# A change to a kernel

A Trainium2 kernel in raw Bass. Each change is traced through the code before it is run; then its result is given, and at the end why.

## The inputs

From the reference program:

~~~python
D_MODEL = 1024
BATCH = 1
SEQ = 512
DEPTH = 1
MIX_WIDTH = D_MODEL
MLSTM_WIDTH = MIX_WIDTH // 2
ATTN_WIDTH = MIX_WIDTH - MLSTM_WIDTH
MLSTM_HEADS = 4
MLSTM_HEAD_DIM = MLSTM_WIDTH // MLSTM_HEADS
MLSTM_QKV_BLOCK = 4
MLSTM_CONV = 5
MLSTM_CHUNK = 64
ATTN_HEAD_DIM = 64
ATTN_HEADS = ATTN_WIDTH // ATTN_HEAD_DIM
DILATED_PATTERNS = ((128, 1), (512, 4), (2048, 16))
ATTN_BLOCK = 64
REL_BUCKETS = 32
REL_MAX_DIST = 1024
N_EXPERTS = 16
EC_CAPACITY_FACTOR = 2
D_FF_EXPERT = 2 * D_MODEL
NORM_EPS = 1e-6
N_MOD = 6
PROJ_WIDTHS = (MLSTM_WIDTH, MLSTM_WIDTH, MLSTM_HEADS, MLSTM_HEADS, MLSTM_HEADS, MLSTM_HEADS,
               ATTN_WIDTH, ATTN_WIDTH, ATTN_WIDTH)
PROJ_TOTAL = sum(PROJ_WIDTHS)
DEPTH_2 = 2
N_META = 16
CHUNK = 128
PAD = (-N_META) % CHUNK
RET_HEADS = 4
RET_DK = 48
RET_DV = 96
RET_QK = RET_HEADS * RET_DK
RET_W = RET_HEADS * RET_DV
POOL_WINDOWS = (2, 4, 8, 16)
POOL_GROUP = 64
POOL_W = len(POOL_WINDOWS) * POOL_GROUP
FOX_HEADS = 6
FOX_DH = 64
def setup_inputs(seed=0):
    out = dict(first_inputs(seed))
    for name, value in second_inputs(seed + 1).items():
        if name != "x":
            out[name + "_2"] = value
    return out
def setup_inputs(seed=0):
    import zlib
    import numpy as np
    out = dict(_drawn_inputs(seed))
    spreads = {}
    factors = {'b_ada': 2.781,
     'norm1_g': 7.167,
     'conv_b': 5.921,
     'b_igate': 8.0,
     'mlstm_norm_g': 8.0,
     'mlstm_skip': 8.0,
     'q_norm_g': 8.0,
     'k_norm_g': 8.0,
     'rel_bias': 4.047,
     'norm2_g': 7.776,
     'b_router': 8.0,
     'ln_emb_g_2': 5.21,
     'ln_emb_b_2': 5.007,
     'ret_gn_g_2': 8.0,
     'ln1_g_2': 3.84,
     'ln1_b_2': 3.758,
     'ln2_g_2': 4.111,
     'ln2_b_2': 3.891}
    for name, (base, spread) in spreads.items():
        noise = np.random.default_rng([zlib.crc32(name.encode()), seed]).standard_normal(out[name].shape)
        drawn = base * np.exp(spread * noise) if base else spread * noise
        out[name] = jnp.asarray(drawn.astype(out[name].dtype))
    for name, factor in factors.items():
        out[name] = (out[name] * factor).astype(out[name].dtype)
    return out
~~~

## The kernel

This version passes the check below. Parts that the changes do not touch are left out, as marked.

~~~python
import math
from contextlib import ExitStack
import numpy as np
import concourse.bass as bass
from concourse import mybir
F32 = mybir.dt.float32
FR = mybir.dt.float32r
ALU = mybir.AluOpType
ACT = mybir.ActivationFunctionType
AX_X = mybir.AxisListType.X
P = 128
S = 512
D = 1024
KC = D // P
TT = S // P
SLOT = 4096
NSLOT = 6
MH, MD = 4, 128
GATE_AT, GATE_W = (0, 64), 104
AH, AD = 8, 64
TAPS = 5
NE, CAP, DFE = 16, 64, 2048
# ... lines 23 to 26 left out
GROUP = 37
# ... lines 28 to 30 left out
META = 16
L2 = S + META
LAYERS = 2
RH, RK, RV = 4, 48, 96
FH, FD = 6, 64
# ... lines 36 to 44 left out
class Plan:
    def __init__(self, stages, base=0):
        self.first, self.size, self.base, self.total = {}, {}, base, 0
        self.start = base
        for name, n in stages:
            assert name not in self.first
            self.first[name], self.size[name] = self.total, n
            self.total += n
    def layer(self, l):
        p = Plan([], self.base)
        p.first, p.size, p.total = self.first, self.size, self.total
        p.start = l * self.total + self.base
        return p
    def count(self, stage, i=None):
        return self.start + (self.first[stage] + (self.size[stage] if i is None else i + 1))
    def claim(self, pe, banks, freed, stage, i):
        n = self.first[stage] + i
        if self.base or n >= len(banks):
            pe.wait_ge(freed, self.start + (n + 1 - len(banks)))
        return banks[(n + (self.start if self.base else 0)) % len(banks)]
    def take(self, eng, banks, filled, stage, i):
        n = self.first[stage] + i
        eng.wait_ge(filled, self.start + (n + 1))
        return banks[(n + (self.start if self.base else 0)) % len(banks)]
def program(nc, a, out):
    with ExitStack() as ctx:
# ... lines 71 to 74 left out
        vpsum = ctx.enter_context(nc.psum_tensor("vpsum", [P, 4, 512], F32))
# ... lines 76 to 91 left out
        HR = 2 * KC * L2 + P - META
# ... lines 93 to 144 left out
        negc = share(1056, L2, rows=FH)
# ... lines 146 to 150 left out
        ident = sb("ident", [P, P])
# ... lines 152 to 195 left out
        v_filled, v_freed = sem("v_filled"), sem("v_freed")
        a_filled, a_freed = sem("a_filled"), sem("a_freed")
# ... lines 198 to 220 left out
        Q_W, K_W, V_W, XM_W, O_W = range(5)
# ... lines 222 to 229 left out
        SLOT_OF = {name: place % NSLOT for name, place, _ in LOADS}
# ... lines 231 to 316 left out
        def rows528(start, n, of=body):
# ... lines 318 to 322 left out
        H, h_hi, h_lo = rows528(0, KC), rows528(4224, KC, stream_r), rows528(0, KC, stream_r)
# ... lines 324 to 329 left out
        mixT, mix_lo, mix_hi = rows528(ML0, KC), rows528(ML0 - HR, KC, work_r), rows528(MH0 - HR, KC, work_r)
# ... lines 331 to 334 left out
        otok, sgr = tokens(T0 + 5888, RH * RV), rows528(T0 + 7808, 3)
        groups20 = body[:, T0 + 5888:T0 + 7808].rearrange("p (g v) -> p g v", v=RV)
        VF_W = FH * FD + FH
        vf, cbb = tokens(T0 + 9392, VF_W), rows528(T0 + 11342, 2)
        qf, kf = rows528(T0, 3), rows528(T0 + 1584, 3)
# ... lines 340 to 349 left out
        opart = rows528(C0, 6)
# ... lines 351 to 353 left out
        colsL = sb("colsL", [P, GROUP])
        GN, PS, LN1G, LN1B, LN2G, LN2B = 0, 3, 5, 13, 21, 29
# ... lines 356 to 362 left out
        vpair = [vpsum[:, 2 * i:2 * i + 2, :] for i in range(2)]
        apair = [apsum[:, 2 * i:2 * i + 2, :] for i in range(2)]
        def flat(b):
            return b.rearrange("p a x -> p (a x)")
        def halves(x):
            return x.rearrange("p (a x) -> p a x", a=2)
        HW = L2 // 2
        def cols(x, whole):
            return x[:, 0:S] if whole else halves(x)
# ... lines 372 to 381 stand in the diff
        def part_columns(x, k, whole):
# ... lines 383 to 396 stand in the diff
        VF = Plan([("out", 2 * TT)], base=VL.layer(LAYERS).start)
        VS = 258
        in_units = [*([("w_in_2", RK * (RH * k + h), 64, 0) for h in range(RH)] for k in range(2)),
                    [("w_in_2", 384, 192, 0), ("w_in_2", 2176, 66, 0)], [("w_in_2", 576, 192, 0), ("w_in_2", 2242, 66, 0)],
                    [("w_in_2", 2308, VS, 0)], [("w_in_2", 768, 256, 0)], [("w_in_2", 1024, 256, 0)], [("w_in_2", 1280, 128, 0), ("w_in_2", 2048, 128, 0)],
                    [("w_in_2", 1792, 256, 0)], [("w_in_2", 1408, 256, 0)], [("w_in_2", 1664, 128, 0)]]
        in_used = [(AL, "rawq", 1), (VL, "rawk", 1), (AL, "vab", 4), (AL, "vab", 4), (AL, "vc", 4), (AL, "gr1", 0), (AL, "u", 0),
                   (AL, "kf", 0), (AL, "kf", 2), (VL, "qf", 1), (VL, "qfl", 0)]
        G_U, K_U2, Q_U2, OP_U = 5, 7, 9, len(in_units)
        KEY_PAIRS = (2, 0, 1)
        UNITS = in_units + [[("w_out_2", 256 * i, 256, 0)] for i in range(4)]
        USED = in_used + [(VL, "op", 2 * i + 1) for i in range(4)]
        FFN_U, DOWN_U = [], []
        for g in range(2):
            FFN_U.append(len(UNITS))
            UNITS += [[("w_ffn1_2", P * (HALF_F * g + i), P, 0), ("w_ffn3_2", P * (HALF_F * g + i), P, 0)] for i in range(HALF_F)]
            USED += [(VL, f"fu{g}", i) for i in range(HALF_F)]
            DOWN_U.append(len(UNITS))
            UNITS += [[("w_ffn2_2", P * m, P, HALF_F * P * g)] for m in range(KC)]
            USED += [(VL, f"dn{g}", m) for m in range(KC)]
        LU = len(UNITS)
# ... lines 418 to 424 left out
        def unit_part(l, n, high, of=wring_r):
            words = unit_rows(n) * sum(cols for _, _, cols, _ in UNITS[n])
            return of[:, unit_slot(l, n), HALF2 * high:HALF2 * high + words]
        def unit_view(l, n, high, of=wring_r):
            return unit_part(l, n, high, of).rearrange("p (c n) -> p c n", c=unit_rows(n))
        loaded2 = [sem(f"loaded2_{i}") for i in range(NSLOT2)]
        const2_in, meta_in, pw_in, par_done = sem("const2_in"), sem("meta_in"), sem("pw_in"), sem("par_done")
# ... lines 432 to 434 left out
        o_rms, o_normed = sem("o_rms"), sem("o_normed")
        f_ln, pooled = sem("f_ln"), sem("pooled")
# ... lines 437 to 443 left out
        part_filled, part_freed, part_set = sem("part_filled"), sem("part_freed"), sem("part_set")
# ... lines 445 to 455 left out
        def _(sp):
# ... lines 457 to 484 left out
            def layer_unit(l, n):
                slot, at = unit_slot(l, n), 0
# ... lines 487 to 491 left out
                else:
                    before = l * LU + n - NSLOT2
                    plan, stage, i = USED[before % LU]
# ... lines 495 to 511 left out
        def _(pool):
# ... lines 513 to 529 left out
            for k in range(2):
                for q in range(2):
                    for d in range(2):
                        at = GATE_AT[k] + 32 * q + 4 * d
# ... lines 534 to 571 left out
            def output_part(h):
                i, k = h // 4, h % 2
                at, words = SLOT_OF[f"out{i}"], slice(2048 * k, 2048 * k + 2048)
# ... lines 575 to 635 left out
            for l in range(LAYERS):
                for g in range(4):
# ... lines 638 to 641 left out
                    pool.dma_start(pwL[r:r + 64, g // 2, r:r + 64],
                                   bass.AP(a["pool_w_2"].tensor, offset, [[64, 64], [1, 64]])).then_inc(pw_in, 16)
                VLl, ALl = VL.layer(l), AL.layer(l)
                pool.wait_ge(a_filled, ALl.count("ro3"))
                link(pool.memset(upad[:, :, 0:PADW], 0.0))
                pool.wait_ge(a_freed, ALl.count("u"))
                def mean(rows, c, s, last=False):
# ... lines 649 to 651 left out
                    if last:
                        minus.then_inc(pooled, 1)
# ... lines 654 to 656 left out
                link(pool.tensor_tensor(sumA[:, :, 1:W_], upad[:, :, 1:W_], upad[:, :, 0:W_ - 1], ALU.add))
                link(pool.tensor_tensor(sumB[high, 3:W_], sumA[high, 0, 3:W_], sumA[high, 0, 1:W_ - 2], ALU.add))
                mean(low, 0, sumA[:, 0, :])
                mean(high, 0, sumB)
                link(pool.tensor_tensor(sumB[:, 3:W_], sumA[:, 1, 3:W_], sumA[:, 1, 1:W_ - 2], ALU.add))
                link(pool.tensor_tensor(sumA[:, 1, 7:W_], sumB[:, 7:W_], sumB[:, 3:W_ - 4], ALU.add))
                link(pool.tensor_tensor(sumB[high, 15:W_], sumA[high, 1, 15:W_], sumA[high, 1, 7:W_ - 8], ALU.add))
# ... lines 664 to 672 stand in the diff
                    pieces = [slice(512 * j, 512 * j + 512) for j in range(4)]
                    for piece in pieces:
                        cut = pool.tensor_copy(unit_part(l, n, True)[:, piece].bitcast(FR), unit_part(l, n, False, wring)[:, piece])
                    cut.then_inc(w_high, 1)
                    pool.wait_ge(w_high, LU * l + n + 1)
# ... lines 678 to 683 stand in the diff
                    pool.dma_start(decay, a["const_decay"]).then_inc(const2_in, 16)
                    pool.dma_start(cosT, a["const_cos"]).then_inc(const2_in, 16)
                    pool.dma_start(sinT, a["const_sin"]).then_inc(const2_in, 16)
        @block.scalar
        def _(act):
# ... lines 689 to 698 left out
            def take(stage, i=0):
                return A.take(act, abank, a_filled, stage, i)
# ... lines 701 to 705 left out
            act.activation(rms1[:], take("ms1p")[:, :], ACT.Copy).then_inc(a_freed, 1)
            b = take("ms1")
            act.activation(rms1[:], b[:, :], ACT.Sqrt, bias=eps1[:, 0:1], scale=1.0 / D).then_inc(a_freed, 1)
            def input_high(i):
                at = SLOT_OF[f"in{i}"]
                act.wait_ge(loaded[at], 16 * NTH[f"in{i}"])
                if HIGH_FREE[i] is not None:
                    act.wait_ge(*HIGH_FREE[i])
                act.activation(ring_r[:, HIGH_SLOT[i], :].bitcast(FR), ring[:, at, :], ACT.Copy).then_inc(in_high, 1)
# ... lines 715 to 769 left out
            for u in range(AU + 1):
# ... lines 771 to 775 left out
                if u < AU:
                    for e in range(2):
                        act.wait_ge(v_freed, V.count(f"logits{u}", e))
                        x, at = weight[:, u % 3, e, :], 2 * (u % 2) + e
# ... lines 780 to 786 left out
            for c in range(2 * MH):
                b = take("qkm", c)
                act.activation((qm if c < MH else km)[:, c % MH, :], b[:, :], ACT.Copy,
                               scale=1.0 if c < MH else 1.0 / math.sqrt(MD)).then_inc(a_freed, 1)
# ... lines 791 to 910 left out
            for l in range(LAYERS):
                VLl, ALl = VL.layer(l), AL.layer(l)
                def take(stage, i=0):
                    return ALl.take(act, apair, a_filled, stage, i)
                def mix_high(c):
                    act.activation(mix_hi[:, c, :].bitcast(FR), mixT[:, c, :], ACT.Copy).then_inc(m_high, 1)
                weights_high(l, 3)
                for j in range(4):
                    b, freed = (take("rawq", j), a_freed) if j < 2 else (VLl.take(act, vpair, v_filled, "rawk", j - 2), v_freed)
                    act.activation(halves(raw[j // 2][:, j % 2, :]), b[:, :, 0:HW], ACT.Copy).then_inc(freed, 1)
                weights_high(l, 4)
                for t in range(5):
                    b = take("vab", t)
                    act.activation(vr[:, t, :].rearrange("p (a c) -> p a c", a=2), b[:, :, 0:192], ACT.Copy)
                    act.activation(vf[:, t, 0:132].rearrange("p (a c) -> p a c", a=2), b[:, :, 192:VS], ACT.Copy).then_inc(a_freed, 1)
                    if t == 1:
                        weights_high(l, 5)
                for t in range(5):
                    act.activation(vf[:, t, 132:VF_W], take("vc", t)[:, 0, 0:VS], ACT.Copy).then_inc(a_freed, 1)
# ... lines 930 to 937 left out
                def gate_rows(h):
                    act.activation(halves(sgr[:, h, :]), take(f"gr{h}")[:, :, 0:HW], ACT.Silu).then_inc(a_freed, 1)
                def retained_out(h):
                    b = flat(take(f"ro{h}"))
                    act.activation(otok[:, 0:TT, RV * h:RV * h + RV], b[:, 0:TT * RV].rearrange("p (t v) -> p t v", t=TT), ACT.Copy)
                    act.activation(otok[0:META, TT, RV * h:RV * h + RV], b[0:META, TT * RV:5 * RV], ACT.Copy).then_inc(a_freed, 1)
# ... lines 944 to 952 left out
                for i in range(2):
                    b = take("u", i)
                    act.activation(upad[:, i, 2 * META:2 * META + HW], b[:, 0, 0:HW], ACT.Copy)
# ... lines 956 to 985 stand in the diff
                        for e in range(2):
                            act.wait_ge(turn_filled[e], n + 1)
                            dst = fprobT[e][:, P * i:P * i + 3 * P * i + P].rearrange("p (t x) -> p t x", x=P)[:, 0::3, :] if i else \
                                fprobT[e][:, 0:P].rearrange("p (t x) -> p t x", x=P)
                            act.activation(dst, abank[e][:, 0:P * (i + 1)].rearrange("p (t x) -> p t x", x=P), ACT.Copy).then_inc(turn_freed[e], 1)
                    m = metas_before(l, u)
                    w = P if i < TT else META
                    act.wait_ge(turnM_filled, m + 1)
                    for e in range(2):
                        last = act.activation(metaT[e][0:META, P * i:P * i + w], abank[2][0:META, P * e:P * e + w], ACT.Copy)
                    last.then_inc(turnM_freed, 1)
                def heads_out(pr):
                    act.wait_ge(fo_filled, FP * l + pr + 1)
                    act.activation(mix_hi[:, 5 + pr, 0:S].bitcast(FR), abank[3][:, :], ACT.Copy).then_inc(m_high, 1)
# ... lines 1000 to 1006 stand in the diff
                    for e in range(2):
                        act.wait_ge(v_freed, VLl.count(f"fs{u}", e))
# ... lines 1009 to 1017 stand in the diff
                act.wait_ge(w_high, LU * l + OP_U + 4)
                last = l == LAYERS - 1
                warm_root(2 * l + 1)
                for c in range(KC):
                    act.wait_ge(v_freed, VLl.count("op", c))
# ... lines 1023 to 1025 left out
                norm(ALl, 0, norm_index(l, 0), colsL[:, LN1B:LN1B + KC], h_hi, last, lambda: weights_high(l, FFN_U[0] + 2))
                def hidden_high(g, n):
                    act.wait_ge(v_freed, VLl.count(f"fu{g}", n))
                    act.activation(hid_hi[:, n, 0:S if last else L2].bitcast(FR), hidden[:, n, 0:S if last else L2], ACT.Copy).then_inc(hid_high, 1)
                for g in range(2):
# ... lines 1031 to 1038 left out
                    for m in range(KC):
# ... lines 1040 to 1042 left out
                        if g == 1:
                            act.wait_ge(v_freed, VLl.count("dn1", m))
# ... lines 1045 to 1047 left out
        def _(dve):
# ... lines 1049 to 1055 left out
            def take(stage, i=0):
                return V.take(dve, vbank, v_filled, stage, i)
# ... lines 1058 to 1107 left out
            at = SLOT_OF[f"in{Q_W}"]
# ... lines 1109 to 1184 left out
            def inverse(u):
                dve.wait_ge(exp_done, 2 * u + 2)
                at = 2 * (u % 2)
# ... lines 1188 to 1201 left out
            for u in range(AU + 2):
                if 1 <= u <= AU:
                    inverse(u - 1)
                if u < AU:
# ... lines 1206 to 1208 left out
                    for e in range(2):
                        if u >= 3:
                            dve.wait_ge(turn_full[e], u - 2)
                        dve.tensor_tensor_reduce(out=weight[:, u % 3, e, :], in0=take(f"logits{u}", e)[:, :], in1=bias[:, pr % 2, e, P * qt:P * qt + S],
                                                 scale=1.0, scalar=3e38, op0=ALU.add, op1=ALU.min,
# ... lines 1214 to 1322 left out
            def select(n, e):
                def flat(x):
                    return x.rearrange("p t a c -> p t (a c)")
# ... lines 1326 to 1354 left out
            def norm(plan, k, src, gain, n, bias=None, whole=False):
# ... lines 1356 to 1358 left out
                def scale(c):
# ... lines 1360 to 1393 left out
            def weights_low(l, n):
                if l == LAYERS:
                    return
                dve.wait_ge(w_high, LU * l + n + 1)
                dve.tensor_tensor(unit_part(l, n, False).bitcast(FR), unit_part(l, n, False, wring), unit_part(l, n, True), ALU.subtract).then_inc(w_low, 1)
# ... lines 1399 to 1405 left out
            for l in range(LAYERS):
                VLl, ALl = VL.layer(l), AL.layer(l)
                def take(stage, i=0):
                    return VLl.take(dve, vpair, v_filled, stage, i)
# ... lines 1410 to 1413 left out
                def mix_low(c):
                    dve.wait_ge(m_high, MIXES * l + c + 1)
                    dve.tensor_tensor(mix_lo[:, c, :].bitcast(FR), mixT[:, c, :], mix_hi[:, c, :], ALU.subtract).then_inc(m_low, 1)
                dve.wait_ge(const2_in, 16 * (5 + 3 * l))
                for j in range(4):
# ... lines 1419 to 1424 left out
                    dve.tensor_tensor((qr, kr)[j // 2][:, j % 2, :], rtmp[:, 0, :], raw_j, ALU.add).then_inc(rot_done, 1)
                for n in range(4, 7):
                    weights_low(l, n)
                dve.wait_ge(a_freed, ALl.count("vc"))
                f_in, f_abs, f_out = (fst[:, k, :].rearrange("p (t h) -> p t h", t=5) for k in range(3))
                dve.tensor_tensor(f_in, vf[:, :, FH * FD:VF_W], bfb[:, l, :].rearrange("p (o h) -> p o h", o=1).broadcast_to([P, 5, FH]), ALU.add).then_inc(f_sum, 1)
# ... lines 1431 to 1451 left out
                dve.tensor_copy(negc, flat(take("negc"))[0:FH, 0:L2]).then_inc(v_freed, 1)
                weights_low(l, 10)
                def by_group(x):
                    return x.rearrange("p (g o) -> p g o", o=1).broadcast_to([P, 20, RV])
                dve.wait_ge(a_freed, ALl.count(f"ro{RH - 1}"))
# ... lines 1457 to 1460 left out
                dve.reduce_sum(gst[:, 1, :], squares20, AX_X).then_inc(o_var, 1)
                dve.wait_ge(o_rms, l + 1)
                link(dve.reciprocal(gst[:, 3, :], gst[:, 2, :]))
# ... lines 1464 to 1479 stand in the diff
                    f = PART_OF[u]
                    m, k = PARTS[f]
                    x = part_columns(opart[:, m - FIRST_PART, :], k, last)
                    dve.wait_ge(part_set, (KC - FIRST_PART) * l + m - FIRST_PART + 1)
                    dve.wait_ge(part_filled, len(PARTS) * l + f + 1)
                    dve.scalar_tensor_tensor(x, x, ALPHA, abank[3][:, 0:w // 2], ALU.mult, ALU.add).then_inc(part_freed, 1)
                def heads_out(pr):
                    dve.wait_ge(m_high, MIXES * l + 5 + 2 * pr + 1)
                    dve.tensor_tensor(mix_lo[:, 5 + pr, 0:S].bitcast(FR), abank[3][:, :], mix_hi[:, 5 + pr, 0:S], ALU.subtract).then_inc(fo_freed, 1)
                    dve.wait_ge(m_high, MIXES * l + 5 + 2 * pr + 2)
# ... lines 1490 to 1497 stand in the diff
                    for e in range(2):
                        b = flat(take(f"fs{u}", e))
                        dve.tensor_tensor_reduce(out=flog[0:n, u % 2, e, 0:wide], in0=b[0:n, 0:wide], in1=cbb[0:n, e, 0:wide], scale=1.0,
                                                 scalar=3e38, op0=ALU.add, op1=ALU.min,
                                                 accum_out=ast[0:n, 2 * (u % 2) + e, 0:1]).then_inc(v_freed, 1)
                    for e in range(2):
                        dve.wait_ge(fprob_done, 2 * (len(FOX) * l + u) + e + 1)
                        at = 2 * (u % 2) + e
# ... lines 1506 to 1514 stand in the diff
                    link(dve.tensor_tensor(X[:, m, 0:w], h_lo[:, m, 0:w], h_hi[:, m, 0:w], ALU.add))
                for m in range(KC):
                    if m < FIRST_PART:
                        residual(m)
                        dve.scalar_tensor_tensor(cols(X[:, m, :], last), cols(X[:, m, :], last), ALPHA, bank(take("op", m), last),
                                                 ALU.mult, ALU.add).then_inc(v_freed, 1)
                    else:
                        dve.tensor_tensor(cols(X[:, m, :], last), cols(opart[:, m - FIRST_PART, :], last), bank(take("op", m), last), ALU.add).then_inc(v_freed, 1)
                    if m in (5, 7):
                        dve.wait_ge(w_low, LU * l + OP_U + 4)
# ... lines 1525 to 1530 left out
                for g in range(2):
                    for n in range(HALF_F):
                        weights_low(l, FFN_U[g] + n + 3)
                        b = take(f"fu{g}", n)
                        dve.wait_ge(a_freed, ALl.count(f"fg{g}", n))
# ... lines 1536 to 1539 left out
                    for m in range(KC):
# ... lines 1541 to 1544 left out
                        if g == 0:
                            dve.scalar_tensor_tensor(x, x, ALPHA, bank(b, last), ALU.mult, ALU.add).then_inc(v_freed, 1)
                        else:
                            dve.tensor_tensor(x, x, bank(b, last), ALU.add).then_inc(v_freed, 1)
# ... lines 1549 to 1558 left out
        def _(pe):
            def vclaim(stage, i=0):
                return V.claim(pe, vbank, v_freed, stage, i)
            def aclaim(stage, i=0):
                return A.claim(pe, abank, a_freed, stage, i)
            def weights(name):
                pe.wait_ge(loaded[SLOT_OF[name]], 16 * NTH[name])
                return chunks(ring[:, SLOT_OF[name], :])
# ... lines 1567 to 1734 left out
            for h in range(MH):
                if h + 1 < MH:
                    memory_scores(h + 1)
                for t in range(TT):
                    for d in range(2):
# ... lines 1740 to 1745 left out
                        for jt in tiles:
                            at = (t - jt if d == 0 else t) * P
# ... lines 1748 to 1843 left out
            def up(e, j, banks):
                for r in range(4):
                    w = expert_weights(e, j + r)
                    for c in range(2):
                        for g in range(2):
                            for blk in range(2):
                                at = DFE * c + 1024 * g + 512 * blk
# ... lines 1851 to 1951 left out
            for l in range(LAYERS):
                VLl, ALl = VL.layer(l), AL.layer(l)
                def vclaim(stage, i=0):
                    return VLl.claim(pe, vpair, v_freed, stage, i)
                def aclaim(stage, i=0):
                    return ALl.claim(pe, apair, a_freed, stage, i)
                def weights(n):
                    pe.wait_ge(w_low, LU * l + n + 1)
                    return unit_view(l, n, True).bitcast(FR), unit_view(l, n, False).bitcast(FR)
                def terms(w, hi, lo):
                    return (w[0], hi), (w[0], lo), (w[1], hi)
                def project(b, w, col, hi, lo, ready=None, whole=False, of=None, opened=0):
                    chunks = w[0].shape[1]
                    for c in of or range(chunks):
                        if ready is not None:
                            ready(c)
                        for i, (w_, x) in enumerate(terms(w, hi, lo)):
                            for dst, x_ in columns(b, x[:, c, :], whole):
                                last = pe.matmul(dst, w_[:, c, col:col + P], x_.bitcast(FR),
                                                 start=c == opened and i == 0, stop=c == chunks - 1 and i == 2)
                    return last
# ... lines 1973 to 1978 left out
                def turn(b, src, i):
                    for t in range(TT):
                        pe.transpose(b[:, P * t:P * t + P], src[:, t, P * i:P * i + P], ident[:])
                    return pe.transpose(b[:, S:L2], src[0:META, TT, P * i:P * i + P], ident[0:META, 0:META])
# ... lines 1983 to 2033 left out
                def gate_sums():
# ... lines 2035 to 2038 left out
                    for t, x0, x1 in ((0, 0, P), (1, 0, P), (2, 0, P), (3, 0, P - META), (3, P - META, P)):
                        at = b[0:FH, META + P * t + x0:META + P * t + x1]
# ... lines 2041 to 2044 left out
                    pe.matmul(b[0:FH, 0:META], meta, tri1[:, 0:META], start=True, stop=True).then_inc(v_filled, 1)
                def retained(h):
                    b = flat(aclaim(f"ro{h}"))
                    pe.wait_ge(v_freed, VLl.count(f"rs{h // 2}"))
# ... lines 2049 to 2061 left out
                front, back = range(KC // 2), range(KC // 2, KC)
# ... lines 2063 to 2066 left out
                gate_rows(b, 0, back).then_inc(a_filled, 1)
# ... lines 2068 to 2072 left out
                gate_rows(b, 1, back).then_inc(a_filled, 1)
# ... lines 2074 to 2078 left out
                retained(2)
                retained(3)
                for i in range(2):
# ... lines 2082 to 2108 stand in the diff
                    b = [flat(vclaim(f"fs{u}", e)) for e in range(2)]
                    at = P * i
                    for x0, x1 in ((0, min(w, S)), (S, w)):
                        if x1 > x0:
                            for e in range(2):
                                rows = slice(64 * e, 64 * e + 64)
                                pe.matmul(b[e][0:n, x0:x1], qf[rows, pr, at:at + n], kf[rows, pr, x0:x1], start=True, stop=False)
# ... lines 2116 to 2123 left out
                def turns(u):
                    pr, i = FOX[u]
                    n, t0, m = fox_width(i)[0], turns_before(l, u), metas_before(l, u)
                    for e in range(2):
                        pe.wait_ge(fnorm_done, 2 * (len(FOX) * l + u) + e + 1)
# ... lines 2129 to 2139 left out
                def values(pr):
                    o, m = abank[3], (FU + 1) * (FP * l + pr + 1) - 1
                    if FP * l + pr >= 1:
                        pe.wait_ge(fo_freed, FP * l + pr)
                    pe.wait_ge(part_freed, parts_before(l, FU * (pr + 1) + 1))
                    pe.wait_ge(turnM_freed, m)
                    for t in range(TT):
                        for e in range(2):
                            pe.wait_ge(turn_freed[e], TT * (FP * l + pr + 1))
                            hv = slice(FD * (2 * pr + e), FD * (2 * pr + e) + FD)
                            pe.matmul(o[64 * e:64 * e + 64, P * t:S], vf[:, t, hv], fprobT[e][:, 4 * P * t:3 * P * t + S], start=t == 0, stop=False)
                    for x0, x1, dst in ((0, S, o), (S, L2, abank[2][:, 2 * P:2 * P + META])):
                        for e in range(2):
                            hv = slice(FD * (2 * pr + e), FD * (2 * pr + e) + FD)
                            last = pe.matmul(dst[64 * e:64 * e + 64, :], vf[0:META, TT, hv], metaT[e][0:META, x0:x1], start=x0 == S, stop=True)
                        last.then_inc(fo_filled if x0 == 0 else turnM_filled, 1)
# ... lines 2156 to 2162 stand in the diff
                        pe.wait_ge(part_freed, parts_before(l, u))
                    for c in range(EARLY):
                        pe.wait_ge(m_low, EARLY * l + c + 1)
                        for j, (w_, x) in enumerate(terms(w, mix_hi, mix_lo)):
                            x_ = part_columns(x[:, c, :], k, l == LAYERS - 1)
                            last = pe.matmul(abank[3][:, 0:x_.shape[1]], w_[:, c, P * (m % 2):P * (m % 2) + P], x_.bitcast(FR),
                                             start=c == 0 and j == 0, stop=c == EARLY - 1 and j == 2)
                    last.then_inc(part_filled, 1)
                end = l == LAYERS - 1
                def output(b, m, chunks):
                    return project(b, weights(OP_U + m // 2), P * (m % 2), mix_hi, mix_lo, whole=end, of=chunks, opened=0 if m < FIRST_PART else EARLY)
# ... lines 2174 to 2180 stand in the diff
                        early_part(u)
# ... lines 2182 to 2191 stand in the diff
                turns(len(FOX) - 1)
                first.append(vclaim("op", 1))
                output(first[1], 1, range(2))
                values(FP - 1)
                output(first[1], 1, range(2, EARLY))
                pe.wait_ge(fo_freed, FP * (l + 1))
                pe.wait_ge(turnM_freed, (FU + 1) * FP * (l + 1))
                for m in range(KC):
                    if m < FIRST_PART:
                        output(first[m], m, range(EARLY, KC)).then_inc(v_filled, 1)
                    else:
                        output(vclaim("op", m), m, range(EARLY, KC)).then_inc(v_filled, 1)
                    if m == 4:
                        banks = first_moments(ALl, 0, X, xsq, norm_index(l, 0), lambda c: pe.wait_ge(v_freed, VLl.count("op", c)), l == LAYERS - 1)
                last_moments(ALl, 0, banks, X, xsq, norm_index(l, 0), lambda c: pe.wait_ge(v_freed, VLl.count("op", c)), end)
# ... lines 2207 to 2210 left out
                side_by_side(outputs, h_hi, h_lo, lambda c: pe.wait_ge(h_low, KC * norm_index(l, 0) + c + 1), end)
                for g in range(2):
                    for n in range(2 if g == 0 else 0, HALF_F):
                        w = weights(FFN_U[g] + n)
                        project(aclaim(f"fg{g}", n), w, 0, h_hi, h_lo, whole=end).then_inc(a_filled, 1)
                        project(vclaim(f"fu{g}", n), w, P, h_hi, h_lo, whole=end).then_inc(v_filled, 1)
                    for m in range(KC):
                        first = (lambda c: pe.wait_ge(hid_low, FC * l + HALF_F * g + c + 1)) if m == 0 else None
                        project(vclaim(f"dn{g}", m), weights(DOWN_U[g] + m), 0, hid_hi, hid_lo, first, end).then_inc(v_filled, 1)
                        if g == 1 and m == 4:
                            banks = first_moments(ALl, 1, X, xsq, norm_index(l, 1), lambda c: pe.wait_ge(v_freed, VLl.count("dn1", c)), end)
                last_moments(ALl, 1, banks, X, xsq, norm_index(l, 1), lambda c: pe.wait_ge(v_freed, VLl.count("dn1", c)), end)
# ... lines 2223 to 2240 left out
    count = sum(((n % dil == 0) & (n // dil <= win // (2 * dil))).astype(np.int64) for win, dil in ((128, 1), (512, 4), (2048, 16)))
    table[32] = np.where(count > 0, np.log(np.maximum(count, 1)), -1e30)
    return table
def block2_tables():
# ... lines 2245 to 2258 left out
    rot = np.zeros((P, P))
# ... lines 2260 to 2281 left out
~~~

## The check

Each version is built for the chip and then run in the instruction-level simulator with its race detector on. The run must end, and the outputs must be finite and agree with the reference within bounds. A version can fail by a data race, a semaphore race, a deadlock, NaN or inf, wrong values, a read of memory that it has not written, or a refusal by the build. The simulator fills memory that was never written with NaN and refuses most reads of bytes that still belong to an earlier tile.

## Change 1, to the kernel above

~~~diff
--- before.py
+++ after.py
@@ -372,10 +372,10 @@
         def bank(b, whole):
             return b[:, 0, :] if whole else b[:, :, 0:HW]
         FP, FU, MIXES = FH // 2, 5, 5 + FH
-        FOX = [(pr, i) for pr in range(FP) for i in (TT, 0, 1, 2, 3)]
+        FOX = [(pr, i) for pr in range(FP) for i in (3, 2, 1, 0, TT)]
         EARLY, FIRST_PART = 5, 2
         PARTS = [(m, k) for m in range(FIRST_PART, KC) for k in range(2)]
-        PART_OF = {u: f for f, u in enumerate(u for u, (_, i) in enumerate(FOX) if i != 0)}
+        PART_OF = {u: f for f, u in enumerate(u for u in range(len(FOX)) if u % FU != 1)}
         assert len(PARTS) == len(PART_OF)
         def parts_before(l, u):
             return len(PARTS) * l + sum(v < u for v in PART_OF)
@@ -383,14 +383,14 @@
             return x[:, S // 2 * k:S // 2 * k + S // 2] if whole else halves(x)[:, k, :]
         def fox_v():
             for u, (pr, i) in enumerate(FOX):
-                if i == TT and pr >= 1:
+                if u % FU == 0 and pr >= 1:
                     yield f"cb{pr}", 2
                 yield f"fs{u}", 2
         VE = Plan([("meta", 1)], base=V.count("rankE"))
         def moments(k):
             return [(f"sum{k}", 1), (f"sq{k}", 1), (f"tok{k}", 1), (f"mean{k}", 1), (f"rstd{k}", 1)]
         AE = Plan(moments("E"), base=A.count("h2tok"))
-        VL = Plan([("rawk", 2), ("rot", 4)] + [(f"rs{j}", 5) for j in range(RH // 2)] + [("negc", 1), ("qf", 2), ("cb0", 2), ("qfl", 1), ("rt", 3)]
+        VL = Plan([("rawk", 2), ("rot", 4)] + [(f"rs{j}", 5) for j in range(RH // 2)] + [("negc", 1), ("rt", 3), ("qf", 2), ("cb0", 1), ("qfl", 1), ("cb0e", 1)]
                   + list(fox_v()) + [("op", KC)] + [st for g in range(2) for st in ((f"fu{g}", HALF_F), (f"dn{g}", KC))], base=VE.count("meta"))
         AL = Plan([("rawq", 2), ("vab", 5), ("vc", 5)] + [(st, 1) for st in ("gr0", "gr1", "ro0", "ro1", "gr2", "ro2", "ro3")]
                   + [("u", 2), ("kf", 3), ("pm", 2)] + moments(0) + [("fg0", HALF_F), ("fg1", HALF_F)] + moments(1), base=AE.count("rstdE"))
@@ -664,9 +664,6 @@
                 mean(low, 1, sumA[:, 1, :])
                 mean(high, 1, sumB, last=True)
                 pool.wait_ge(pooled, l + 1)
-                for i in range(KC - FIRST_PART):
-                    m = FIRST_PART + i
-                    pool.tensor_tensor(opart[:, i, :], h_lo[:, m, :], h_hi[:, m, :], ALU.add).then_inc(part_set, 1)
                 for n in range(OP_U + 1, OP_U + 4):
                     pool.wait_ge(w_low, LU * l + n)
                     pool.wait_ge(loaded2[unit_slot(l, n)], 16 * unit_loads(l, n))
@@ -678,6 +675,10 @@
                     for piece in pieces:
                         cut = pool.tensor_tensor(unit_part(l, n, False)[:, piece].bitcast(FR), unit_part(l, n, False, wring)[:, piece], unit_part(l, n, True)[:, piece], ALU.subtract)
                     cut.then_inc(w_low, 1)
+                    if n == OP_U + 1:
+                        for i in range(KC - FIRST_PART):
+                            m = FIRST_PART + i
+                            pool.tensor_tensor(opart[:, i, :], h_lo[:, m, :], h_hi[:, m, :], ALU.add).then_inc(part_set, 1)
                 pool.wait_ge(w_low, LU * l + OP_U + 4)
                 if l < LAYERS - 1:
                     pool.wait_ge(v_freed, VLl.count("op"))
@@ -956,30 +957,38 @@
                     act.activation(upad[:, i, META:2 * META], b[:, 1, HW - META:HW], ACT.Copy)
                     act.activation(upad[:, i, 2 * META + HW:META + L2], b[:, 1, 0:HW - META], ACT.Copy).then_inc(a_freed, 1)
                 weights_high(l, 10)
+                def keys_out(n):
+                    i, b = KEY_PAIRS[n], take("kf", n)
+                    act.activation(kf[:, i, META:META + HW], b[:, 0, 0:HW], ACT.Copy)
+                    act.activation(kf[:, i, 0:META], b[:, 1, HW - META:HW], ACT.Copy)
+                    act.activation(kf[:, i, META + HW:L2], b[:, 1, 0:HW - META], ACT.Copy).then_inc(a_freed, 1)
+                def bias_copied(stage, at, e):
+                    b = VLl.take(act, vpair, v_filled, stage, at)
+                    act.activation(halves(cbb[:, e, :]), b[:, :, 0:HW], ACT.Copy).then_inc(v_freed, 1)
+                def key_bias_copied(pr):
+                    for e in range(2):
+                        bias_copied(f"cb{pr}", e, e)
+                def pool_mixed(i):
+                    act.activation(mixT[:, 3 + i, :], flat(take("pm", i))[:, 0:L2], ACT.Copy, scale=colsL[:, PS + i:PS + i + 1]).then_inc(a_freed, 1)
+                    act.wait_ge(a_freed, ALl.count("pm", i))
+                    mix_high(3 + i)
+                keys_out(0)
                 act.wait_ge(o_centered, l + 1)
                 act.activation(squares20, groups20, ACT.Square).then_inc(o_sq, 1)
                 act.wait_ge(o_var, l + 1)
                 act.activation(gst[:, 2, :], gst[:, 1, :], ACT.Sqrt, bias=eps2[:, 0:1], scale=1.0 / RV).then_inc(o_rms, 1)
-                for n, i in enumerate(KEY_PAIRS):
-                    b = take("kf", n)
-                    act.activation(kf[:, i, META:META + HW], b[:, 0, 0:HW], ACT.Copy)
-                    act.activation(kf[:, i, 0:META], b[:, 1, HW - META:HW], ACT.Copy)
-                    act.activation(kf[:, i, META + HW:L2], b[:, 1, 0:HW - META], ACT.Copy).then_inc(a_freed, 1)
-                def key_bias_copied(pr):
-                    for e in range(2):
-                        b = VLl.take(act, vpair, v_filled, f"cb{pr}", e)
-                        act.activation(halves(cbb[:, e, :]), b[:, :, 0:HW], ACT.Copy).then_inc(v_freed, 1)
-                act.wait_ge(v_freed, VLl.count("qf"))
-                key_bias_copied(0)
+                keys_out(1)
+                keys_out(2)
                 weights_high(l, OP_U)
                 for i in range(3):
                     act.wait_ge(v_freed, VLl.count("rt", i))
                     mix_high(i)
-                for i in range(2):
-                    act.activation(mixT[:, 3 + i, :], flat(take("pm", i))[:, 0:L2], ACT.Copy, scale=colsL[:, PS + i:PS + i + 1]).then_inc(a_freed, 1)
-                for i in range(2):
-                    act.wait_ge(a_freed, ALl.count("pm", i))
-                    mix_high(3 + i)
+                pool_mixed(0)
+                act.wait_ge(v_freed, VLl.count("qf"))
+                bias_copied("cb0", 0, 0)
+                pool_mixed(1)
+                act.wait_ge(v_freed, VLl.count("qfl"))
+                bias_copied("cb0e", 0, 1)
                 def turned(u):
                     n, i = turns_before(l, u), FOX[u][1]
                     if i < TT:
@@ -1000,7 +1009,7 @@
                     act.wait_ge(turnM_filled, (FU + 1) * (FP * l + pr + 1))
                     act.activation(mix_hi[:, 5 + pr, S:L2].bitcast(FR), abank[2][:, 2 * P:2 * P + META], ACT.Copy).then_inc(m_high, 1)
                 for u, (pr, i) in enumerate(FOX):
-                    if i == TT and pr >= 1:
+                    if u % FU == 0 and pr >= 1:
                         key_bias_copied(pr)
                         turned(u - 1)
                     n, w = fox_width(i)
@@ -1009,9 +1018,9 @@
                         x = flog[0:n, u % 2, e, 0:w]
                         act.activation(x, x, ACT.Exp, bias=ast[0:n, 2 * (u % 2) + e, 0:1], scale=-1.0,
                                        accum_out=ast[0:n, 2 * (u % 2) + e, 2:3]).then_inc(fprob_done, 1)
-                    if u >= FU + 1 and i == 0:
+                    if u >= FU + 1 and u % FU == 1:
                         heads_out(pr - 1)
-                    if i != TT:
+                    if u % FU:
                         turned(u - 1)
                 turned(len(FOX) - 1)
                 heads_out(FP - 1)
@@ -1464,16 +1473,19 @@
                 dve.tensor_tensor(groups20, groups20, by_group(gst[:, 3, :]), ALU.mult).then_inc(o_normed, 1)
                 def query(i, stage, at):
                     dve.tensor_scalar(halves(qf[:, i, :]), take(stage, at)[:, :, 0:HW], -1.0 / math.sqrt(FD), None, ALU.mult).then_inc(v_freed, 1)
-                query(0, "qf", 0)
-                query(1, "qf", 1)
-                weights_low(l, OP_U)
-                dve.wait_ge(v_freed, VLl.count("cb0"))
-                query(2, "qfl", 0)
                 for i in range(3):
                     dve.scalar_tensor_tensor(mixT[:, i, :], flat(take("rt", i))[:, 0:L2], colsL[:, GN + i:GN + i + 1], sgr[:, i, :],
                                              ALU.mult, ALU.mult).then_inc(v_freed, 1)
-                for c in range(EARLY):
-                    mix_low(c)
+                weights_low(l, OP_U)
+                mix_low(0)
+                mix_low(1)
+                query(0, "qf", 0)
+                mix_low(2)
+                query(1, "qf", 1)
+                mix_low(3)
+                mix_low(4)
+                dve.wait_ge(v_freed, VLl.count("cb0"))
+                query(2, "qfl", 0)
                 last = l == LAYERS - 1
                 w = S if last else L2
                 def part_out(u):
@@ -1490,8 +1502,8 @@
                     dve.tensor_tensor(mix_lo[:, 5 + pr, S:L2].bitcast(FR), abank[2][:, 2 * P:2 * P + META], mix_hi[:, 5 + pr, S:L2], ALU.subtract).then_inc(turnM_freed, 1)
                 for u, (pr, i) in enumerate(FOX):
                     n, wide = fox_width(i)
-                    dve.wait_ge(v_freed, VLl.count(f"cb{pr}"))
-                    if i == TT:
+                    dve.wait_ge(v_freed, VLl.count(f"cb{pr}" if pr else "cb0e"))
+                    if u % FU == 0:
                         part_out(u)
                     if u >= 2:
                         dve.wait_ge(turnM_filled, metas_before(l, u - 2) + 1)
@@ -1506,9 +1518,9 @@
                         link(dve.reciprocal(ast[0:n, at, 3:4], ast[0:n, at, 2:3]))
                         x = flog[0:n, u % 2, e, 0:wide]
                         dve.tensor_scalar(x, x, ast[0:n, at, 3:4], None, ALU.mult).then_inc(fnorm_done, 1)
-                    if 1 <= i < TT:
+                    if u % FU >= 2:
                         part_out(u)
-                    if u >= FU + 1 and i == 0:
+                    if u >= FU + 1 and u % FU == 1:
                         heads_out(pr - 1)
                 heads_out(FP - 1)
                 def residual(m):
@@ -2082,27 +2094,36 @@
                     project(aclaim("u", i), weights(G_U + 1 + i), P * (1 - i), h_hi, h_lo).then_inc(a_filled, 1)
                 for n, i in enumerate(KEY_PAIRS):
                     project(aclaim("kf", n), weights(K_U2 + (n + 1) // 2), P * ((n + 1) % 2), h_hi, h_lo).then_inc(a_filled, 1)
+                def bias_row(stage, at, pr, e):
+                    b = vclaim(stage, at)
+                    for k in range(2):
+                        last = pe.matmul(b[:, k, 0:HW], ident[0:FH, 2 * pr + e:2 * pr + e + 1].broadcast_to([FH, P]), halves(negc)[:, k, :], start=True, stop=True)
+                    last.then_inc(v_filled, 1)
                 def key_bias(pr):
                     for e in range(2):
-                        b = vclaim(f"cb{pr}", e)
-                        for k in range(2):
-                            last = pe.matmul(b[:, k, 0:HW], ident[0:FH, 2 * pr + e:2 * pr + e + 1].broadcast_to([FH, P]), halves(negc)[:, k, :], start=True, stop=True)
-                        last.then_inc(v_filled, 1)
-                for i in range(2):
-                    project(vclaim("qf", i), weights(Q_U2), P * i, h_hi, h_lo).then_inc(v_filled, 1)
-                pe.wait_ge(v_freed, VLl.count("negc"))
-                key_bias(0)
-                project(vclaim("qfl"), weights(Q_U2 + 1), 0, h_hi, h_lo).then_inc(v_filled, 1)
-                for i in range(3):
-                    b = flat(vclaim("rt", i))
-                    pe.wait_ge(o_normed, l + 1)
-                    turn(b, otok, i).then_inc(v_filled, 1)
-                for i in range(2):
+                        bias_row(f"cb{pr}", e, pr, e)
+                def pool_mix(i):
                     b = flat(aclaim("pm", i))
-                    pe.wait_ge(pooled, l + 1)
-                    pe.wait_ge(pw_in, 64 * (l + 1))
+                    if i == 0:
+                        pe.wait_ge(pooled, l + 1)
+                        pe.wait_ge(pw_in, 64 * (l + 1))
                     pe.matmul(b[:, 0:S], pwL[:, i, :], sumA[:, i, 2 * META:META + L2], start=True, stop=True)
                     pe.matmul(b[:, S:L2], pwL[:, i, :], sumA[:, i, META:2 * META], start=True, stop=True).then_inc(a_filled, 1)
+                pe.wait_ge(o_normed, l + 1)
+                for i in range(3):
+                    turn(flat(vclaim("rt", i)), otok, i).then_inc(v_filled, 1)
+                project(vclaim("qf", 0), weights(Q_U2), 0, h_hi, h_lo).then_inc(v_filled, 1)
+                pool_mix(0)
+                b = vclaim("qf", 1)
+                project(b, weights(Q_U2), P, h_hi, h_lo, of=front)
+                pe.wait_ge(v_freed, VLl.count("negc"))
+                bias_row("cb0", 0, 0, 0)
+                project(b, weights(Q_U2), P, h_hi, h_lo, of=back).then_inc(v_filled, 1)
+                pool_mix(1)
+                b = vclaim("qfl")
+                project(b, weights(Q_U2 + 1), 0, h_hi, h_lo, of=front)
+                bias_row("cb0e", 0, 0, 1)
+                project(b, weights(Q_U2 + 1), 0, h_hi, h_lo, of=back).then_inc(v_filled, 1)
                 def scores(u):
                     pr, i = FOX[u]
                     n, w = fox_width(i)
@@ -2156,7 +2177,7 @@
                 def early_part(u):
                     pr, i = FOX[u]
                     m, k = PARTS[PART_OF[u]]
-                    drained, w = FP * l + pr - (i == TT and pr >= 1), weights(OP_U + m // 2)
+                    drained, w = FP * l + pr - (u % FU == 0 and pr >= 1), weights(OP_U + m // 2)
                     if drained >= 1:
                         pe.wait_ge(fo_freed, drained)
                     if parts_before(l, u) >= 1:
@@ -2174,7 +2195,7 @@
                 pe.wait_ge(a_freed, ALl.count("pm"))
                 pe.wait_ge(mask_done, 2)
                 for u, (pr, i) in enumerate(FOX):
-                    if i == TT:
+                    if u % FU == 0:
                         if pr >= 1:
                             key_bias(pr)
                             turns(u - 1)
@@ -2182,10 +2203,10 @@
                         scores(u)
                     else:
                         scores(u)
-                        if u >= FU + 1 and i == 0:
+                        if u >= FU + 1 and u % FU == 1:
                             values(pr - 1)
                         turns(u - 1)
-                        if i >= 1:
+                        if u % FU >= 2:
                             early_part(u)
                 first = [vclaim("op", 0)]
                 output(first[0], 0, range(EARLY))
~~~

### Trace

1. Hunks in order.
- `FOX` order becomes (3,2,1,0,TT); `PART_OF` is keyed on `u % FU != 1`.
- `fox_v` keys `cb{pr}` on `u % FU == 0`. `VL` becomes negc, rt(3), qf(2), cb0(1), qfl(1), cb0e(1), which renumbers `v_filled`/`v_freed` over the two `vpair` pairs.
- Pool: the six `opart` adds (`part_set`) move behind the cut of unit OP_U+1.
- Scalar: `keys_out`, `bias_copied` and `pool_mixed` are split out and interleaved (`kf`, `cbb`, `mixT`, `m_high`).
- Scalar and Vector FOX loops: `i` tests become `u % FU` tests.
- Vector: rt now comes before the queries, with `mix_low` interleaved; the cb wait for pr 0 becomes `cb0e`.
- PE: the new order is rt, qf0, pm0, half of qf1, cb0, rest of qf1, pm1, half of qfl, cb0e, rest of qfl.
- PE FOX loop and `early_part`: tests on `u % FU`.

2. Part counts. `PARTS` has 6*2 = 12 entries. Of u = 0..14, those with `u % 5 == 1` are 1, 6 and 11, so `PART_OF` also has 12 and the assert holds. PE calls `early_part` at u%5 = 0, 2, 3, 4, and Vector calls `part_out` at u%5 = 0 and >= 2. The two sets agree.

3. Does the new FOX order break the turn or meta counts? `values(pr-1)` still comes at u = 5pr+1, before `turns(u-1)`. The total number of metas is 18 per layer, as `(FU + 1) * FP` expects. The bodies of `turns_before` and `metas_before` are left out, so whether they count by u or by i cannot be settled. In `values`, the wait `turn_freed[e] >= TT*(FP*l+pr+1)` covers four turns in any order, and the `fprobT` slices depend on t alone. The printed lines show no fault here.

4. Claim order on the V plan. Let q be the absolute zero-based index of qf0. Then qf1 = q+1, cb0 = q+2, qfl = q+3, cb0e = q+4. The PE claims in that order. `claim` waits for `v_freed` >= index+1-2: q+1 for cb0 (qf0 freed), q+2 for qfl (qf1 freed), q+3 for cb0e (cb0 freed). By index parity, qf1 and qfl share one pair, and qf0, cb0 and cb0e share the other. No pair is handed out while it is still in use, provided each release count is honest.

5. Fill order on the same plan. Claim order is not the order of the increments. The PE code is:
`b = vclaim("qf", 1)`, `project(b, weights(Q_U2), P, h_hi, h_lo, of=front)` with no increment, `bias_row("cb0", 0, 0, 0)` ending in `last.then_inc(v_filled, 1)`, then `project(..., of=back).then_inc(v_filled, 1)`.
Values of `v_filled`: q before qf0, q+1 after qf0, q+2 after the cb0 row, and q+3 only after the back half of qf1.

6. Who waits for q+2? Vector's `query(1, "qf", 1)` calls `VLl.take`, which does `eng.wait_ge(filled, self.start + (n + 1))`. For absolute index q+1 this is q+2. The cb0 increment meets it. At that point the qf1 pair holds chunks 0..3 only. The PE still has to issue chunks 4..7, each with three terms over two column halves, 24 matmuls into `b[:, 0:2]`. Vector reads `b[:, :, 0:HW]` of that same pair.

7. Does anything else hold Vector back? Before `query(1, ...)` it runs the three rt takes, `weights_low(l, OP_U)`, `mix_low(0)`, `mix_low(1)`, `query(0, ...)` and `mix_low(2)`. The last waits for `m_high` >= MIXES*l+3, which Scalar raises in `mix_high(2)` after `v_freed` of rt. The `w_high` wait is met by Scalar's `weights_high(l, OP_U)`, ahead of those. None of these depends on the back half of qf1. Scalar's `bias_copied("cb0", 0, 0)` itself waits for `v_freed` of qf, so it comes after Vector's read and cannot protect it. The next PE claim, qfl, waits for qf1's release but sits after the back half in PE order, so it orders nothing for that half.

8. Could a PE wait inside the back half order the two? `project` has no `ready` there, and `weights(Q_U2)` waits for `w_low` of unit 9, an increment that Vector made earlier. PE may write while Vector reads. The Trainium skill's PSUM page says two engines on one bank and quadrant at once raise a collision, and a partial sum may be read only when synchronised. Matmuls complete in program order, but that orders cb0 only after the front half, not after the back half.

9. The same pattern in qfl. `v_filled` is q+3 after qf1, and the `bias_row("cb0e", ...)` increment makes it q+4. `query(2, "qfl", 0)` waits for q+4. Vector may therefore read qfl's pair while the back half of qfl is still to be accumulated. This is a second instance.

10. Do the front/back splits that already stand close this? Gate rows end with `gate_rows(b, 0, back).then_inc(a_filled, 1)`; what is filled between their halves is left out. In the output phase, `first` claims op0 and op1 as the last V entries before their own fills, and no later V entry is filled before op0's increment. The new code fills a later V entry while an earlier one is open.

11. Deadlock before that point? Scalar now reaches `weights_high(l, OP_U)` before qf is released. Unit 11 reuses the slot of unit 11-NSLOT2, and NSLOT2 is left out. If NSLOT2 were 2, the load would wait for qf1 and close a cycle. At 3 or 4 it needs kf2 or kf0, which `keys_out` has already released. The FFN loop's `weights_low(l, FFN_U[g] + n + 3)` prepares three units ahead of the one in use, which suggests at least 4. The remaining waits proceed: pm0 is issued before qf1, and cb0 needs only negc.

12. Other moved pieces. The rt turns wait for `o_normed`, which Vector raises before taking rt. `cbb[:, 1]` is covered by Vector's wait on `cb0e`, whose release follows that of cb0. The `opart` adds only move later, and both `part_out` and the final residual use come after `part_set`.

13. Weighing. The certain fault is the missing order between PE's back-half writes and Vector's reads of qf1, met in layer 0, with qfl second. All `v_filled` increments here come from one in-order engine, so the fault lies in the PSUM accesses rather than in competing increments. The wait passes one fill too early whatever the timing, so the race detector should report a data race before wrong values can be compared. A slot cycle or a hidden turn count is only possible. The forecast is a data race on the `vpair` bank of qf1.

Verdict before the run: it fails with a data race (chance of passing: 4 in 100).

### Result

The version failed with a data race.

~~~text
PsumBankConflict: PSUM bank conflict (core 0): DVE READ(vpsum) and the earlier PE WRITE(vpsum) both use PSUM bank 0, partitions 0-31, and nothing orders them: the earlier instruction is PE instruction #5205 and engine DVE is only synchronized with PE instructions through #5200.
Prior Instruction I-8792 :  PE Matmult out=[dt.float32@vpsum_set:[[2048, 128], [1, 264]]] in=[dt.float32r@stream_r_set+6336:[[8560, 128], [1, 264]], dt.float32r@wring_r_set+9408:[[16512, 128], [1, 128]]] start_tensor_calc=False stop_tensor_calc=False tile_size=(128, 128) tile_position=(0, 0) 
Current Instruction I-3867 : DVE TensorScalarPtr wait:S[v_filled]>=171 out=[dt.float32@body_set+9088:[[32864, 128], [1, 528]]] in=[dt.float32@vpsum_set:[[2048, 128], [512, 2], [1, 264]], -0.125] op0=AluOpType.mult reverse0=False op1=AluOpType.bypass reverse1=False apply_transpose=False is_tensor_scalar_addr=False is_scalar_tensor_tensor=False is_tensor_tensor_scan=False negate_second_output=False  update:S[v_freed]++1
~~~

## Trying a fix

Steps 5, 6 and 9 found it. DVE's `v_filled`>=171 orders PE only through #5200; PE #5205 still accumulates `h_hi` chunk 4 into bank 0. Each back half must increment before its bias row does, which restores plan order without renumbering releases; `qfl` needs the same.

~~~diff
--- before.py
+++ after.py
@@ -2117,12 +2117,12 @@
                 b = vclaim("qf", 1)
                 project(b, weights(Q_U2), P, h_hi, h_lo, of=front)
+                project(b, weights(Q_U2), P, h_hi, h_lo, of=back).then_inc(v_filled, 1)
                 pe.wait_ge(v_freed, VLl.count("negc"))
                 bias_row("cb0", 0, 0, 0)
-                project(b, weights(Q_U2), P, h_hi, h_lo, of=back).then_inc(v_filled, 1)
                 pool_mix(1)
                 b = vclaim("qfl")
                 project(b, weights(Q_U2 + 1), 0, h_hi, h_lo, of=front)
+                project(b, weights(Q_U2 + 1), 0, h_hi, h_lo, of=back).then_inc(v_filled, 1)
                 bias_row("cb0e", 0, 0, 1)
-                project(b, weights(Q_U2 + 1), 0, h_hi, h_lo, of=back).then_inc(v_filled, 1)
                 def scores(u):
                     pr, i = FOX[u]
~~~

With both swaps, fills follow the plan: qf0, qf1, cb0, qfl, cb0e, so each take counts its own completed fill. The releases keep that order through the existing waits, and cb0 still needs only qf0's release, so no new cycle appears. The first race stopped the run early: an aliased buffer, or the left-out `turns_before` and `metas_before` under the new `FOX` order, could still fail. Passing is more likely than not. Chance of passing: 76 in 100.

The patched version passed the check.

The pass bears out the cause with the two swaps taken together, and no second fault shows in the checked run; the patched version was not run on a chip. The patch cures the fault and gives up only the placing of each bias row between the two halves of a projection; the other moves of the change stay. "Each back half must increment before its bias row does" is too strong: renumbering the plan, releases included, could serve too. Neither swap was tested alone, so the pass does not show by itself that the `qfl` swap was needed; that follows from the code.

## Why change 1 failed

The deciding rule comes from the code: `take` counts fills, so the order of the fill increments must be plan order, whatever the order of the claims. In the original kernel both `qf` projections were filled before `key_bias(0)` began, and the `qfl` projection began only after it. A chip would be harmed: the reader can take unfinished sums, and an overlap on one bank and quadrant raises a collision and mostly returns wrong data.

The trace in hindsight. Steps 5 and 6 decided it, and the message confirms them; the 24 remaining matmuls recount correctly as 4*3*2.

One side remark in step 11 is false: "cb0 needs only negc". `vclaim` for cb0 also waits for `v_freed` q+1, the release of qf0, as step 4 had said; no deadlock follows.

Step 9's second race, on `qfl`, follows from the code but was not run to a report. The patched version lacks it, since the whole `qfl` projection increments `v_filled` before the `cb0e` row does.

Step 13's "met in layer 0" is right, though the message names no layer: its `v_filled`>=171 is the count of qf1 in layer 0. Steps 3 and 11 leaned on left-out bodies and `NSLOT2`, and step 10 left the gate rows open; the patched version reports no fault there.

To carry over. When a counted-semaphore plan is reordered so that one PSUM accumulation is split around another stage's fill, check that plan order equals the order of the fill increments, not the order of the claims, and that the releases follow the same order.
